# A change to a kernel

A Trainium2 kernel in raw Bass. Each change is traced through the code before it is run; then its result is given, and at the end why.

## The inputs

From the reference program:

~~~python
D_MODEL = 1024
BATCH = 1
SEQ = 512
DEPTH = 2
ATT_HEADS = 8
ATT_HEAD_DIM = 64
ATT_WIDTH = ATT_HEADS * ATT_HEAD_DIM
DILATED_PATTERNS = ((128, 1), (512, 4), (2048, 16))
ATT_BLOCK = 128
ROPE_THETA = 500000.0
ROPE_DIM = ATT_HEAD_DIM // 4
MLSTM_HEADS = 4
MLSTM_HEAD_DIM = 128
MLSTM_WIDTH = MLSTM_HEADS * MLSTM_HEAD_DIM
MLSTM_CHUNK = 64
CONV_WIDTH = 4
FORGET_BIAS = 3.0
D_FF = 4 * D_MODEL
NORM_EPS = 1e-6
COL_AQ = 0
COL_AK = COL_AQ + ATT_WIDTH
COL_AV = COL_AK + ATT_WIDTH
COL_MQ = COL_AV + ATT_WIDTH
COL_MK = COL_MQ + MLSTM_WIDTH
COL_MV = COL_MK + MLSTM_WIDTH
COL_MO = COL_MV + MLSTM_WIDTH
COL_MI = COL_MO + MLSTM_WIDTH
COL_MF = COL_MI + MLSTM_HEADS
COL_GA = COL_MF + MLSTM_HEADS
COL_GB = COL_GA + D_MODEL
D_IN = COL_GB + D_MODEL
DEPTH_2 = 1
SSD_HEADS = 16
SSD_HEAD_DIM = 64
SSD_INNER = SSD_HEADS * SSD_HEAD_DIM
SSD_GROUPS = 2
SSD_STATE = 128
SSD_CONV_DIM = SSD_INNER + 2 * SSD_GROUPS * SSD_STATE
SSD_CHUNK = 128
ATT_KV_HEADS = 2
IDX_HEADS = 4
def setup_inputs(seed=0):
    out = dict(first_inputs(seed))
    for name, value in second_inputs(seed + 1).items():
        if name != "x":
            out[name + "_2"] = value
    return out
def setup_inputs(seed=0):
    import zlib
    import numpy as np
    out = dict(_drawn_inputs(seed))
    spreads = {}
    factors = {'conv_b': 3.061}
    for name, (base, spread) in spreads.items():
        noise = np.random.default_rng([zlib.crc32(name.encode()), seed]).standard_normal(out[name].shape)
        drawn = base * np.exp(spread * noise) if base else spread * noise
        out[name] = jnp.asarray(drawn.astype(out[name].dtype))
    for name, factor in factors.items():
        out[name] = (out[name] * factor).astype(out[name].dtype)
    return out
~~~

## The kernel

This version passes the check below. Parts that the changes do not touch are left out, as marked.

~~~python
import math
from contextlib import ExitStack
import numpy as np
import concourse.bass as bass
from concourse import mybir
F32 = mybir.dt.float32
F32R = mybir.dt.float32r
I32 = mybir.dt.int32
ACT = mybir.ActivationFunctionType
ALU = mybir.AluOpType
AX = mybir.AxisListType
P = 128
T = 512
TT = T // P
D = 1024
KD = D // P
DEPTH = 2
EPS = 1e-6
BIG = 1e30
SLOT = 2048
UC = SLOT // KD
UT = UC // P
ARENA = 25728
HEADS, HD = 8, 64
MH, MD = 4, 128
CONV = 4
DFF = 4 * D
AQ, AK, AV, MQ, MK, MV, MO = (512 * i for i in range(7))
# ... lines 29 to 33 left out
ROPE_THETA, ROPE_DIM = 500000.0, HD // 4
# ... lines 35 to 46 left out
FF2 = 2816
TOPK = 128
# ... lines 49 to 55 stand in the diff
C_END = C_CNT + len(WINDOWS) * 16
def up32(n):
    return (n + 31) // 32 * 32
def constants():
    c = np.zeros((P, C_END), np.float32)
# ... lines 61 to 73 stand in the diff
    for b in range(TT):
        dist = i[:, None] - i[None, :] + (TT - 1 - b) * P
        n = sum(((dist >= 0) & (dist % dil == 0) & (dist <= win)).astype(int) for win, dil in PATTERNS)
# ... lines 77 to 83 stand in the diff
        c[:, C_CNT + 16 * g:C_CNT + 16 * (g + 1)] = 1.0 / np.minimum(np.arange(1, 17), w)
    return c
class Stage:
    side, begin, budget = None, 0, 0
    def __init__(self, k, name, prev):
        self.k, self.name, self.prev, self.ends = k, name, prev, []
        self.base = dict(k.tallies.get(name, {}))
    def beside(self, side, begin, budget):
        self.side, self.begin, self.budget = side, begin, budget
# ... lines 93 to 95 left out
    def side_pe(self, pe, n, steps):
        if self.side:
            self.side.emit_pe(pe, self.share(n + 1, steps))
    def side_out(self, who, eng, n, steps):
        if self.side:
            self.side.emit_out(who, eng, self.share(n, steps))
    def sem(self, name):
        key = f"{self.name}_{name}"
        if key not in self.k.named:
            self.k.named[key] = self.k.new_sem(key)
        return self.k.named[key]
    def at(self, name, n):
        return self.sem(name), n + self.base.get(name, 0)
    def tally(self):
        return {}
    def settle(self):
        total = self.k.tallies.setdefault(self.name, {})
        for name, n in self.tally().items():
            total[name] = total.get(name, 0) + n
    def join(self, eng):
        for p in self.prev:
            for s, v in p.ends:
                eng.wait_ge(s, v)
    def sp(self, e): pass
# ... lines 120 to 122 left out
class Kern:
    def __init__(self, nc, ctx):
        self.nc, self.ctx, self.named, self.tallies, self.tiles = nc, ctx, {}, {}, {}
        self.top = (nc.sbuf_base + 31) // 32 * 32
    def new_sem(self, name):
        return self.ctx.enter_context(self.nc.semaphore(name))
    def at(self, name, off, cols, dt=F32, parts=P):
        assert off + cols <= self.arena_words, (name, off, cols)
        key = name, off, cols, dt, parts
        if key not in self.tiles:
            same = sum(1 for known in self.tiles if known[0] == name)
            self.tiles[key] = self.nc.alloc_sbuf_tensor_at(f"{name}_{same}" if same else name, [parts, cols], dt,
                                                           offset=self.arena + 4 * off)
        return self.tiles[key]
# ... lines 137 to 142 left out
    def const(self, c):
        return self.cst[:, c:c + P]
    def col(self, c):
        return self.pall[:, c:c + 1]
# ... lines 147 to 168 left out
def load_unit(k, sp, u0, du, src, cols):
    slot = k.slot(u0)
    if not (isinstance(du, int) and u0 + du < 2):
        sp.wait_ge(k.split, du * CHUNKS + (u0 - 1) * CHUNKS)
    n = src.shape[1]
    dst = k.wraw[:, slot * SLOT:slot * SLOT + n * cols].rearrange("p (k n) -> p k n", n=cols)
# ... lines 175 to 248 left out
class Hand(Stage):
    ACC, SUMS, RSTD = 5, 6, 7
    def __init__(self, k, prev, tile, w, at, rstd, seed=KD - 1):
        super().__init__(k, "hand", prev)
        self.tile, self.w, self.rstd, self.seed = tile, w, rstd, seed
        self.order = [t for t in range(KD) if t != seed]
        self.sq = [k.at(f"hand_square{t}", at + t * T, T)[:, :] for t in range(KD)]
        self.acc = self.sq[seed]
        self.diag = self.sq[self.order[1]]
        self.ahead = None
        self.ends = [self.at("rstd", 1), self.at("recip", 1)]
# ... lines 260 to 266 left out
        act.activation(self.k.hh(t), self.x(t), ACT.Copy, scale=self.w(t)).then_inc(self.sem("hi"), 1)
# ... lines 268 to 275 left out
    def add(self, dve, n):
        t, ps = self.order[n], self.k.ps[:, self.ACC, :]
        dve.wait_ge(*self.at("squared", max(t, self.seed) + 1))
        if n:
            dve.wait_ge(*self.at("added", n))
        out = self.acc if n == KD - 2 else ps
        dve.tensor_tensor(out, ps, self.sq[t], ALU.add).then_inc(self.sem("added"), 1)
# ... lines 283 to 305 left out
    def act(self, act):
# ... lines 307 to 311 left out
        act.activation(k.root[:, 0:TT], k.ps[:, self.SUMS, 0:TT], ACT.Sqrt, bias=k.eps[:, 0:1],
                       scale=1.0 / D).then_inc(self.sem("root"), 1)
# ... lines 314 to 325 left out
class TwoNorms(Hand):
    FIRST, ACC2 = 5, 4
    def __init__(self, k, prev, tile, w, w1, w1sq, at, rstd):
        super().__init__(k, prev, tile, w, at, rstd)
        self.w1, self.w1sq = w1, w1sq
        self.acc2, self.diag2 = self.sq[self.order[0]], self.sq[self.order[2]]
        self.r1, self.r2 = k.stat[:, 0:TT], k.stat[:, TT:2 * TT]
        self.m2, self.root2 = k.stat[:, 2 * TT:3 * TT], k.stat[:, 3 * TT:4 * TT]
# ... lines 334 to 336 left out
        t, ps = self.order[n], self.k.ps[:, self.ACC2, :]
# ... lines 338 to 362 left out
    def act(self, act):
# ... lines 364 to 368 left out
        act.activation(k.root[:, 0:TT], k.ps[:, self.SUMS, 0:TT], ACT.Sqrt, bias=k.eps[:, 0:1],
                       scale=1.0 / D).then_inc(self.sem("root"), 1)
        act.wait_ge(*self.at("first", 3))
        act.activation(self.root2, self.m2, ACT.Sqrt, bias=k.eps[:, 0:1], scale=1.0 / D)\
# ... lines 373 to 391 left out
    def __init__(self, k, hand):
        super().__init__(k, "first_norm", [])
        self.hand = hand
        self.ends = [hand.at("normed", KD)]
# ... lines 396 to 402 left out
class LastNorm(Hand):
    SUMS, SLOTS = 7, 3
    def __init__(self, k, prev, tile, w, at):
        super(Hand, self).__init__(k, "hand", prev)
        self.tile, self.w = tile, w
        self.sq = [k.at(f"last_square{t}", at + t * T, T)[:, :] for t in range(self.SLOTS)]
        self.acc = k.at("last_sum", at + self.SLOTS * T, T)[:, :]
        self.ends = [self.at("recip", 1)]
    def tile_act(self, act, t):
# ... lines 412 to 416 left out
        act.activation(self.x(t), self.x(t), ACT.Copy, scale=self.w(t)).then_inc(self.sem("hi"), 1)
# ... lines 418 to 422 left out
    def add(self, dve, t):
        dve.wait_ge(*self.at("squared", t + 1))
        if t > 1:
            dve.wait_ge(*self.at("added", t - 1))
        dve.tensor_tensor(self.acc, self.acc, self.sq[(t - 1) % self.SLOTS], ALU.add).then_inc(self.sem("added"), 1)
    def act(self, act):
        k = self.k
        act.activation(k.eps[:, 4:5], k.eps[:, 0:1], ACT.Sqrt)
        act.wait_ge(*self.at("sums", 1))
# ... lines 432 to 439 stand in the diff
        super().__init__(k, name, prev)
        self.units, self.jobs, self.pieces = [], [], []
        self.pos = {"pe": 0, "act": 0, "dve": 0}
        self.joined = set()
        self.early = self.posts = 0
        self.hand, self.before, self.hooks = hand, before, {}
# ... lines 446 to 448 left out
    def unit(self, src, kt, cols, xh, xl, jobs):
# ... lines 450 to 454 left out
        for job in jobs:
            job.n, job.u, job.kt, job.cols, job.xh, job.xl = len(self.jobs), u, kt, cols, xh, xl
            job.last, job.lead, job.chunked = job is jobs[-1], lead, short and job is jobs[0]
            if job.n < 4:
                job.need = [*job.need, self.before.tile(job.n)]
# ... lines 460 to 481 left out
    def ends_at(self, upto=None):
        n = sum(1 for job in self.jobs if upto is None or job.end <= upto)
        ends = [self.at(f"bank{b}", (n + 3 - b) // 4) for b in range(min(4, n))]
        return ends + [self.posted(self.jobs[n - 1])] if self.jobs[n - 1].posts else ends
    def read(self, job):
        return self.at(f"bank{job.n % 4}", job.n // 4 + 1)
    def posted(self, job):
        return self.at("post", job.posts)
    def sp(self, sp):
# ... lines 491 to 494 left out
        if who not in self.joined:
            self.joined.add(who)
            self.join(eng)
    def done(self, eng, job):
        if job.last:
            eng.wait_ge(self.k.unit_used, job.u + 1)
        else:
            eng.wait_ge(*self.at("job", job.early))
    def lead_pe(self, pe, jobs):
        k = self.k
        for job in jobs:
# ... lines 506 to 508 left out
                [k.unit_used if job.last else self.sem("job") for job in jobs])
# ... lines 510 to 520 left out
    def step_pe(self, pe, job, t, i):
# ... lines 522 to 524 left out
        if job.chunked and t in (None, t0) and i and parts(i, job.cols) > parts(i - 1, job.cols):
# ... lines 526 to 538 left out
        else:
            _, t1, off, width, pitch = job.tm
# ... lines 541 to 550 left out
            mm.then_inc(k.unit_used if job.last else self.sem("job"), 1)
    def emit_out(self, who, eng, upto):
        while self.pos[who] < len(self.jobs) and self.jobs[self.pos[who]].end <= upto:
# ... lines 554 to 556 left out
            if job.who == who:
                self.done(eng, job)
                job.evac(eng, job.n % 4).then_inc(self.sem(f"bank{job.n % 4}"), 1)
            if who == "act":
                if job.last and not job.lead and job.u + 2 < self.k.units:
                    hi_unit(self.k, eng, job.u + 2, 0)
# ... lines 563 to 568 stand in the diff
        self.jobs, self.upto = jobs, upto or len(jobs.pieces)
        self.ends = [e for p in prev for e in p.ends] + jobs.ends_at(ends or upto)
    def pe(self, pe):
        self.jobs.emit_pe(pe, self.upto)
    def act(self, act):
        self.jobs.emit_out("act", act, self.upto)
# ... lines 575 to 615 stand in the diff
        self.q, self.kk, self.v, self.mask, self.yhi, self.ylo, self.bias = q, kk, v, mask, yhi, ylo, bias
        self.ns = k.at(f"{name}_negscores", ns, 2 * T)
# ... lines 618 to 622 left out
        self.ends = [self.at("lo", self.pairs)]
        self.steps = 3 * (self.N + 3)
    PROBS, TURNED, ROW = TT * (TT + 1) // 2 * P, 13 * P, 3 * P
# ... lines 626 to 636 left out
    def pe(self, pe):
        k = self.k
        self.join(pe)
        for n in range(self.N + 3):
# ... lines 641 to 663 left out
            if 0 <= m < self.N:
                for j in range(2):
# ... lines 666 to 671 left out
                    tr.then_inc(self.sem("turned"), 1)
# ... lines 673 to 706 left out
    def act(self, act):
        k = self.k
        self.join(act)
        for n in range(self.N + 3):
# ... lines 711 to 728 left out
            if 0 <= m < self.N:
                p, i = divmod(m, TT)
                for j in range(2):
# ... lines 732 to 735 left out
                    dst = self.pt[:, a:a + (i + 1) * self.ROW].rearrange("p (b q) -> p b q", q=self.ROW)
# ... lines 737 to 739 left out
class Conv(Stage):
    def __init__(self, k, name, prev, src, dst, tiles, wcol, bcol, jobs, ahead):
        super().__init__(k, name, prev)
        self.src, self.dst, self.tiles, self.wcol, self.bcol = src, dst, tiles, wcol, bcol
        self.jobs, self.ahead = jobs, 2 * ahead
        self.ends = [self.at("silu", tiles)]
# ... lines 746 to 751 left out
        job = self.jobs[t]
        return self.side.posted(job) if job.post else self.side.read(job)
    def act(self, act):
        k = self.k
        self.join(act)
        for p in range(0, self.tiles + self.ahead, 2):
            if p < self.tiles:
                self.side.emit_out("act", act, self.jobs[p + 1].end)
            for t in range(p, min(p + 2, self.tiles)):
                act.wait_ge(*self.ready(t))
                act.activation(self.dst[:, t * T:(t + 1) * T], self.tap(t, 0), ACT.Identity,
                               bias=k.col(self.bcol + t), scale=k.col(self.wcol + t))\
# ... lines 764 to 792 left out
    def __init__(self, k, name, prev, tmp, out, w, pre, also=None):
        super().__init__(k, name, prev)
        self.also = also
        self.tmp, self.out, self.w, self.pre = tmp, out, w, pre
        self.ends = [self.at("step", 11)]
# ... lines 798 to 839 left out
    def __init__(self, k, name, prev, rows, p0, n, out):
        super().__init__(k, name, prev)
        self.rows, self.p0, self.n, self.out = rows, p0, n, out
        self.ends = [self.at("cols", 1)]
# ... lines 844 to 851 left out
        tr.then_inc(self.sem("turned"), 1)
# ... lines 853 to 857 left out
    def __init__(self, k, name, prev, sp, g8):
        super().__init__(k, name, prev)
        self.spf, self.g8 = sp, g8
        self.ends = [self.at("emt", 1)]
# ... lines 862 to 869 left out
        tr.then_inc(self.sem("rows"), 1)
# ... lines 871 to 907 left out
        act.activation(k.acol[:, 16:32], k.ps[:, 7, 0:16], ACT.Exp).then_inc(self.sem("emt"), 1)
# ... lines 909 to 914 left out
        self.conv = conv
        self.qk, self.v, self.mo, self.yhi, self.ylo, self.ncol = qk, v, mo, yhi, ylo, ncol
# ... lines 917 to 923 left out
        self.ends = [self.at("lo", MH), self.at("hi", MH)]
# ... lines 925 to 983 left out
        st = k.stat
# ... lines 985 to 1092 left out
    def __init__(self, k, name, hand, before, g, merged):
        super().__init__(k, name, [hand], hand, before)
        self.g, self.merged, self.gated, self.rstd = g, merged, 0, hand.rstd
        self.users = [None] * 4
        self.final = {}
    def tally(self):
        return {**super().tally(), "gated": self.gated}
    def gate(self, wgate, half, bias=None, free=()):
        k = self.k
        self.gates = []
# ... lines 1103 to 1118 left out
    def up(self, wup, kt, y, half, add, need=(), free=()):
# ... lines 1120 to 1145 left out
    def __init__(self, k, name, prev, x, hi, lo, upto, tile, part=None):
        super().__init__(k, name, prev)
        self.x, self.hi, self.lo, self.upto, self.tile = x, hi, lo, upto, tile
        self.t0 = part.upto if part else 0
        if part:
            self.base = part.base
        self.ends = [self.at("lo", upto)]
# ... lines 1153 to 1169 left out
    def __init__(self, k, name, prev, w, x, xh, xl, read):
        super().__init__(k, name, prev)
        self.read = read
        self.w, self.x, self.xh, self.xl = w, x, xh, xl
        self.u0 = units(k, 4)
        self.ends = [self.at("added", 8)]
# ... lines 1176 to 1223 left out
    def __init__(self, k, prev, hand, lead, free, src, n, fhi, flo, scr):
        super().__init__(k, "up", prev)
        self.rstd, self.lead, self.free = hand.rstd, hand if lead else None, free
        self.src, self.n, self.fhi, self.flo = src, n, fhi, flo
        self.r = scr[0]
        self.f = scr[1]
        self.u0 = units(k, n)
        self.ends = [self.at("lo", n), self.at("hi", n)]
        self.banks = [self.at("r", n)]
# ... lines 1233 to 1303 left out
    def __init__(self, k, name, hand, free, src, n, fhi, flo, scr):
        super().__init__(k, name, [hand])
        self.lead, self.rstd, self.free = hand, hand.rstd, free
        self.src, self.n, self.fhi, self.flo = src, n, fhi, flo
        self.r, self.f = scr[0][:, :], scr[1][:, :]
        self.u0 = units(k, 2 * n)
        self.ends = [self.at("lo", n), self.at("hi", n)]
        self.banks = [self.at("a", n), self.at("b", n)]
# ... lines 1312 to 1373 left out
class Down(Stage):
    hand = None
    def __init__(self, k, name, prev, up, src, n, fhi, flo):
        super().__init__(k, name, prev)
        self.up = up
        self.src, self.n, self.fhi, self.flo = src, n, fhi, flo
        self.u0 = units(k, n)
        self.ends = [self.at("added", 8)]
# ... lines 1382 to 1385 left out
    def sp(self, sp):
# ... lines 1387 to 1454 left out
class Params(Stage):
    def __init__(self, k, name, sets, norm, at):
        super().__init__(k, name, [])
        self.sets, self.norm = sets, norm
        self.prow = [k.at(f"{name}_rows{i}", at + i * P, P) for i in range(len(sets))]
        self.nrow = k.at(f"{name}_norm", at + len(sets) * P, P)
        self.ends = [self.at("cols", 1 + len(sets) + 2 + DEPTH)]
    def turn_norm(self, pe):
        k = self.k
        pe.transpose(k.ps[:, 7, 0:KD], self.nrow[0:KD, :], k.const(C_ID)[0:KD, 0:KD])\
          .then_inc(self.sem("turned"), 1)
    def norm_dve(self, dve):
        k = self.k
        dve.wait_ge(*self.at("turned", 1))
        dve.tensor_copy(k.first[:, :], k.ps[:, 7, 0:KD]).then_inc(self.sem("cols"), 1)
    def turn(self, pe):
        k = self.k
        pe.wait_ge(*self.at("landed", 16 * sum(len(rows) for rows, _ in self.sets)))
# ... lines 1473 to 1475 left out
        tr.then_inc(self.sem("turned"), 1)
    def dve(self, dve):
        k = self.k
        dve.wait_ge(*self.at("turned", 2))
        for i, (_, dst) in enumerate(self.sets):
            dve.tensor_copy(dst, k.ps[:, 7, i * P:i * P + NPC]).then_inc(self.sem("cols"), 1)
        dve.wait_ge(*self.at("cols", 1 + len(self.sets)))
# ... lines 1483 to 1486 left out
        for l in range(DEPTH):
            a = l * NPC + B1 + 24
            dve.tensor_scalar(k.hbias[:, l * 20:l * 20 + 20], k.pall[:, a:a + 20], 0.5, None, ALU.mult)\
               .then_inc(self.sem("cols"), 1)
class Loads(Stage):
    def __init__(self, k, name, prev, params, angles, table, units):
        super().__init__(k, name, prev)
# ... lines 1494 to 1507 stand in the diff
        self.bcasts = bcasts
        self.ends = [self.at("landed", 16 * len(bcasts))]
    def tally(self):
        return {"landed": 16 * len(self.bcasts)}
    def act(self, act):
        for dst, src in self.bcasts:
            act.dma_start(dst, src).then_inc(self.sem("landed"), 16)
class Fill(Stage):
    def __init__(self, k, name, prev, fills):
        super().__init__(k, name, prev)
        self.fills = fills
        self.ends = [self.at("filled", len(fills))]
# ... lines 1520 to 1525 left out
class Setup(Stage):
    def __init__(self, k, name, prev, x, params, loads):
        super().__init__(k, name, prev)
        self.x, self.params, self.loads = x, params, loads
        self.xtm = k.at("setup_x", 0, TT * D)
        self.ends = [loads.at("table", 16)]
    def tile(self, t):
        return self.at("fm_dve" if t % 2 else "fm_act", t // 2 + 1)
    def pe(self, pe):
        k = self.k
        pe.wait_ge(*self.loads.at("identity", 32))
        self.params.turn_norm(pe)
        for t in range(TT):
            pe.wait_ge(*self.at(f"x{t}", 16))
            for c in range(KD):
                if t == 0 and c == KD - 1:
                    pe.wait_ge(*self.params.at("cols", 1))
                tr = pe.transpose(k.ps[:, c, t * P:(t + 1) * P],
                                  self.xtm[:, t * D + c * P:t * D + (c + 1) * P], k.const(C_ID))
                if t == TT - 1:
                    tr.then_inc(self.sem("turned"), 1)
    def act(self, act):
# ... lines 1548 to 1552 left out
        act.wait_ge(*self.params.at("cols", 1))
        for c in range(0, KD, 2):
            act.wait_ge(*self.at("turned", c + 1))
# ... lines 1556 to 1559 left out
        for t in range(KD):
            self.hand.square(act, t)
        self.hand.ahead = 2
# ... lines 1563 to 1568 stand in the diff
            dve.tensor_copy(k.xT[:, c * T:(c + 1) * T], k.ps[:, c, :]).then_inc(self.sem("fm_dve"), 1)
        dve.wait_ge(*self.params.at("cols", 1))
        for t in range(4):
            self.hand.lo(dve, t)
        self.hand.last_dve(dve)
class Angles(Stage):
# ... lines 1575 to 1582 stand in the diff
        sp.dma_start(self.posi[:, :], self.positions.broadcast_to([P, T])).then_inc(self.sem("pos"), 16)
    def dve(self, dve):
# ... lines 1585 to 1608 left out
class Rotary(Stage):
    def __init__(self, k, name, prev, angles):
        super().__init__(k, name, prev)
        self.rs, self.rc = angles.w[2], angles.w[3]
        self.ends = [self.at("cos", 1)]
    def act(self, act):
        k = self.k
        self.join(act)
        act.activation(k.sin[:, :], self.rs[:, :], ACT.Sin).then_inc(self.sem("sines"), 1)
        act.activation(k.cos[:, :], self.rc[:, :], ACT.Sin).then_inc(self.sem("sines"), 1)
    def dve(self, dve):
        k = self.k
        dve.wait_ge(*self.at("sines", 2))
        dve.tensor_scalar(k.cos[:, :], k.cos[:, :], k.cst[:, C_MSK:C_MSK + 1], k.cst[:, C_UNM:C_UNM + 1],
                          ALU.mult, ALU.add).then_inc(self.sem("cos"), 1)
class DtPrep(Stage):
    STEPS = 8
    def __init__(self, k, name, prev, rows, s):
        super().__init__(k, name, prev)
        self.rows, self.s = rows, s
        self.ends = [self.at("scan", 10), self.at("exps", 3)]
    def pe(self, pe):
# ... lines 1631 to 1636 left out
        tr.then_inc(self.sem("rows"), 1)
# ... lines 1638 to 1655 left out
    def dve(self, dve):
# ... lines 1657 to 1659 left out
        dve.memset(self.rows[:, T:2 * T], 0.0).then_inc(self.sem("clear"), 1)
# ... lines 1661 to 1664 left out
        dve.wait_ge(*self.at("rows", 1))
        dve.tensor_copy(self.rows[0:SH, 0:T], k.ps[0:SH, 4, :]).then_inc(step, 1)
# ... lines 1667 to 1683 left out
class SsdPrep(Stage):
    def __init__(self, k, name, prev, conv, c, xs, bt, cb):
        super().__init__(k, name, prev)
        self.conv, self.c, self.xs, self.bt, self.cb = conv, c, xs, bt, cb
        self.ends = [self.at("tm_act", 5), self.at("tm_dve", 5), self.at("cb", 2)]
# ... lines 1689 to 1699 left out
            tr.then_inc(self.sem("turned"), 1)
# ... lines 1701 to 1709 left out
    def tm(self, c):
# ... lines 1711 to 1738 left out
        self.c, self.xs, self.bt, self.cb, self.rows, self.s, self.sz = c, xs, bt, cb, rows, s, sz
# ... lines 1740 to 1745 left out
        self.ends = [self.at("normed", TT)]
# ... lines 1747 to 1888 left out
    def __init__(self, k, name, prev, y, wcol, yhi, ylo):
        super().__init__(k, name, prev)
        self.y, self.wcol, self.yhi, self.ylo = y, wcol, yhi, ylo
        self.ends = [self.at("lo", KD)]
# ... lines 1893 to 1903 left out
            tr.then_inc(self.sem("turned"), 1)
# ... lines 1905 to 1925 left out
    def __init__(self, k, name, prev, u, a, b, pooled, wsrc, w, scol, yhi, ylo):
        super().__init__(k, name, prev)
        self.u, self.ab, self.pooled, self.wsrc, self.w = u, (a, b), pooled, wsrc, w
        self.scol, self.yhi, self.ylo = scol, yhi, ylo
        self.ends = [self.at("lo", len(WINDOWS))]
# ... lines 1931 to 1983 left out
class Keys:
    def __init__(self, ends):
        self.ends = ends
class Dup(Stage):
    def __init__(self, k, name, prev, pairs):
        super().__init__(k, name, prev)
        self.pairs = pairs
        self.ends = [self.at("copied", 16 * len(pairs))]
    def act(self, act):
        self.join(act)
        for dst, src in self.pairs:
            act.dma_start(dst, src).then_inc(self.sem("copied"), 16)
class Select(Stage):
    def __init__(self, k, name, prev, qi, ki, wi, r, sc, m8):
        super().__init__(k, name, prev)
        self.qi, self.ki, self.wi, self.r, self.sc, self.m8 = qi, ki, wi, r, sc, m8
        self.ends = [self.at("mask", TT - 1)]
# ... lines 2001 to 2070 left out
class Store(Stage):
    def __init__(self, k, name, prev, norm, out):
        super().__init__(k, name, prev)
        self.norm, self.out = norm, out
        self.y = k.at("store_y", 0, TT * D)
    def pe(self, pe):
        k = self.k
        for t in range(TT):
            for c in range(KD):
# ... lines 2080 to 2087 left out
                if c % 4 == 3:
                    tr.then_inc(self.sem("turned"), 1)
# ... lines 2090 to 2093 left out
    def act(self, act):
        k = self.k
        self.join(act)
        for t in range(TT):
            act.wait_ge(*self.at("turned", 2 * t + 1))
            act.activation(self.half(t, 0), k.ps[:, 2 * t, :], ACT.Copy, scale=k.rtok[:, t:t + 1])\
               .then_inc(self.sem("low"), 1)
    def dve(self, dve):
        k = self.k
        self.join(dve)
        for t in range(TT):
            dve.wait_ge(*self.at("turned", 2 * t + 2))
            dve.tensor_scalar(self.half(t, 1), k.ps[:, 2 * t + 1, :], k.rtok[:, t:t + 1], None, ALU.mult)\
               .then_inc(self.sem("high"), 1)
    def sp(self, sp):
        for t in range(TT):
            sp.wait_ge(*self.at("low", t + 1))
            sp.wait_ge(*self.at("high", t + 1))
            sp.dma_start(self.out[0, t * P:(t + 1) * P, :], self.y[:, t * D:(t + 1) * D])\
              .then_inc(self.sem("stored"), 16)
        sp.wait_ge(*self.at("stored", 16 * TT))
# ... lines 2115 to 2118 left out
def rows_of(w, l, a, n):
    return w[bass.ds(l, 1), a:a + n * P].rearrange("l (a p) -> (l a) p", p=P)
# ... lines 2121 to 2143 left out
NPC = 104
NMIX, CW, CB, MN, NMLP, B1, B2 = 0, 8, 40, 48, 52, 60, 88
S_FIN1, S_N1, S_CW, S_CB, S_SN, S_PS, S_N2, S_FIN2 = 0, 8, 16, 64, 76, 84, 88, 96
def adder(k, st):
    def add(cls, *a, prev=None, **kw):
        stage = cls(k, *a[:1], st[-1:] if prev is None else prev, *a[1:], **kw)
        stage.settle()
        st.append(stage)
        return stage
    return add
def first_steps(k, A, table, st):
    sets = []
    for l in range(DEPTH + 1):
        if l < DEPTH:
            rows = [(rows_of(A["norm_mix_w"], l, 0, 8), NMIX, 8),
# ... lines 2159 to 2161 left out
                    (rows_of(A["b_in"], l, GA, 16), B2, 16)]
        else:
            rows = [(A["final_norm_w"].rearrange("(a p) -> a p", p=P), S_FIN1, 8),
                    (rows_of(A["norm1_w_2"], 0, 0, 8), S_N1, 8),
                    (A["conv_w_2"][0].rearrange("j (a p) -> (j a) p", p=P), S_CW, 48),
                    (rows_of(A["conv_b_2"], 0, 0, 12), S_CB, 12), (rows_of(A["ssd_norm_w_2"], 0, 0, 8), S_SN, 8),
# ... lines 2168 to 2175 stand in the diff
    st += [loads, setup]
    return setup, angles, params
def norm_col(k, l, c):
    return lambda t: k.col(l * NPC + c + t)
def first_layer(k, l, A, st, before, setup, angles, params):
    add = adder(k, st)
    o_qk, o_v = 0, 4096
# ... lines 2183 to 2185 left out
    o_ya = up32(o_cv + 8 * (T + CONV - 1))
    o_scr = o_ya + 4096
    o_vb = o_scr + 6144
    c0 = l * NPC
    qk = k.at("qk", o_qk, 8 * T)
    v = k.at("v", o_v, TT * 512)
    mv = k.at("mv", o_mv, TT * MH * (MD + 1))
    mo = k.at("mo", o_mo, 4 * T)
    cv = k.at("conv_in", o_cv, 8 * (T + CONV - 1))
    mqk = k.at("conv_out", o_qk, 8 * T)
    vb = k.at("token_bias", o_vb, 520)
    rstd = k.at("rstd", 25184, T)[:, :]
# ... lines 2198 to 2203 stand in the diff
                              20480, rstd)
    hand.settle()
    st += [hand] if l else [params, hand]
    spread = add(Spread, "spread", [(vb[:, a:a + n], A["b_in"][l:l + 1, c:c + n].broadcast_to([P, n]))
                                        for a, c, n in ((0, MV, 512), (512, MI, 8))])
    mv4 = mv[:, :].rearrange("p (t h d) -> p t h d", h=MH, d=MD + 1)
    cv3 = cv[:, :].rearrange("p (t w) -> p t w", w=T + CONV - 1)
    fill = add(Fill, "fill", [(mv[:, :].rearrange("p (g d) -> p g d", d=MD + 1)[:, :, MD:MD + 1], 1.0),
                              (cv3[:, :, 0:CONV - 1], 0.0)], prev=[])
    w_in = A["w_in"]
    g, merged = k.at("gate", o_scr + Mlstm.SCRATCH, 4 * T), k.at("merged", o_cv, 8 * T)
    side = Branches(k, "side", hand, before, g, merged)
    if l == 0:
        side.prev = [hand, params]
    def plain(c0, cols, jobs):
        return side.unit(weight(w_in, l, 0, D, c0, cols), KD, cols, k.hh, k.hl, jobs)
    def scaled(dst, c, post=None, waits=()):
        def evac(dve, bank):
            for s, n in waits:
# ... lines 2223 to 2230 stand in the diff
            return dve.tensor_tensor(dst, k.ps[:, bank, :].rearrange("p (t f) -> p t f", t=2),
                                     k.rtok[:, 2 * half:2 * half + 2].unsqueeze(2).broadcast_to([P, 2, UC]), ALU.mult)
        return Job("dve", evac, tm=(2 * half, 2 * half + 2, 0, UC, UC))
    def conv_in(t):
        a = t * (T + CONV - 1) + CONV - 1
        return biased(cv[:, a:a + T], t, B1 + 12 + t)
    def values(j, half):
        def evac(dve, bank):
            for s, n in spread.ends:
                dve.wait_ge(s, n)
            bias = vb[:, j * UC:(j + 1) * UC].rearrange("p (h d) -> p h d", d=MD)
# ... lines 2242 to 2248 left out
    def out_gate(t, waits=()):
        dst = mo[:, t * T:(t + 1) * T]
        return scaled(dst, t, lambda act: act.activation(
            dst, dst, ACT.Tanh, scale=0.5, bias=k.hbias[:, l * 20 + t:l * 20 + t + 1]), waits)
    g8 = k.small[:, 0:32]
    grows = k.at("input_forget_rows", o_mo + 3 * T, T)
    def gate_out(dve, cols):
        for s, n in spread.ends:
            dve.wait_ge(s, n)
# ... lines 2258 to 2265 stand in the diff
        grows[0:8, :], k.ps[0:8, bank, :], rstd[0:8], ALU.mult), c=0, rows=8)])
    for j in range(2):
        qkv_at = plain(AV + j * UC, UC, [att_values(j, 0), att_values(j, 1)])
    for j in range(4):
        plain(MQ + j * UC, UC, [conv_in(2 * j), conv_in(2 * j + 1)])
# ... lines 2271 to 2274 left out
    def tiles(x):
        return lambda i: x[:, i * T:(i + 1) * T]
    def gate(n, half, free):
        gcol, b0 = ((GA, 4), (GB, 12))[n]
        side.gate(lambda c: weight(w_in, l, 0, D, gcol + c, UC), half,
                  bias=lambda t: k.hbias[:, l * 20 + b0 + t:l * 20 + b0 + t + 1], free=free)
    def up(n, half, need, free):
        w, y = (("w_proj_att", ya), ("w_proj_mlstm", yb))[n]
        side.up(lambda c, cols: weight(A[w], l, 0, 512, c, cols), 4, (tiles(y[0]), tiles(y[1])), half, n > 0,
                need=need, free=free)
# ... lines 2285 to 2287 left out
    rest = add(Rest, "to_gates", side, gates_at + BESIDE1["turn"], gates_at, prev=[])
    at = gates_at + BESIDE1["turn"]
    if l == 0:
        rotary = Rotary(k, "rotary", [angles], angles)
# ... lines 2292 to 2296 left out
        -1.0, None, ALU.mult))
    at = forget.beside(side, at, BESIDE1["forget"])
# ... lines 2299 to 2318 stand in the diff
    mlstm.mo_ready = [side.posted(side.jobs[-1])]
    gate(0, 1, ())
    up(0, 1, (), ())
    gate(1, 0, ())
    up(1, 0, mlstm.ends, ())
# ... lines 2324 to 2329 left out
    at = mlstm.beside(side, at, BESIDE1["mlstm"])
# ... lines 2331 to 2342 left out
    before = proj
    for half in range(2):
# ... lines 2345 to 2348 left out
        before = add(Down, "down", up, lambda j, i, half=half: weight(
            A["w_ff2"], l, i * 256 + (half * DFF // 2 + j * 256), 256, 0, D), 8, *f)
    return before
def second_layer(k, A, out, st, before):
    add = adder(k, st)
    l = 0
    c0 = DEPTH * NPC
# ... lines 2356 to 2358 left out
    o_scr = o_c + 12 * T
# ... lines 2360 to 2367 left out
    rows = k.at("s_rows", o_rows, 2 * T)
    sm = k.at("s_small", o_small, 576)
    s, at = {}, 0
# ... lines 2371 to 2378 left out
    before.hand = hand = TwoNorms(k, [before], before.tile, lambda t: k.fw[:, t:t + 1],
                                  lambda t: k.col(c0 + S_FIN1 + t), lambda t: k.fw[:, KD + t:KD + t + 1], 20480, rstd)
# ... lines 2381 to 2402 left out
    side = Branches(k, "side", hand, before, g, merged)
    def plain(c0, cols, jobs):
        return side.unit(weight(w_in, l, 0, D, c0, cols), KD, cols, k.hh, k.hl, jobs)
    def silu_z(j, half):
        def evac(act, bank):
# ... lines 2408 to 2413 left out
    def scaled(dve, dst, bank, p=slice(0, P), scale=1.0):
        return dve.scalar_tensor_tensor(dst, k.ps[p, bank, :], scale, rstd[p], ALU.mult, ALU.mult)
    def copy(dst, c, scale=1.0):
# ... lines 2417 to 2428 left out
        for sem, n in spread.ends:
# ... lines 2430 to 2454 left out
    side.hooks = {4: [hand.sums], 8: [hand.spread]}
# ... lines 2456 to 2462 left out
    at = dt_at + BESIDE2["turn"]
# ... lines 2464 to 2466 left out
        for sem, n in spread.ends:
# ... lines 2468 to 2470 left out
    at = dt.beside(side, at, BESIDE2["dt"])
# ... lines 2472 to 2474 left out
    at = decay.beside(side, at, BESIDE2["decay"])
    conv = add(Conv, "conv", xbc, c, 12, c0 + S_CW, c0 + S_CB, xbc_jobs, 1, prev=[fill])
    at = conv.beside(side, at, BESIDE2["conv"])
    prep = add(SsdPrep, "prep", conv, c, xs, bt, cb, prev=[decay])
    assert xbc_jobs[-1].end <= at < z_at
    at = prep.beside(side, at, z_at - at)
    both = Dup(k, "dup_keys", [Keys(keys)], [(ki[HD:P, :], ki[0:HD, :])])
    both.settle()
    ssd = add(Ssd, "ssd", c, xs, bt, cb, rows, s, sz, o_scr, z_jobs, both, prev=[prep, decay])
    at = ssd.beside(side, z_at, BESIDE2["ssd"])
# ... lines 2485 to 2487 left out
    at = ssd_out.beside(side, at, q_at + 2 * UT * KD // 2 - at)
# ... lines 2489 to 2492 left out
        for half in range(2):
# ... lines 2494 to 2506 left out
    at = sel.beside(side, at, BESIDE2["select"])
# ... lines 2508 to 2510 left out
    att = add(Attention, "att", lambda h: q[h % 2 * HD:(h % 2 + 1) * HD, h // 2 * T:(h // 2 + 1) * T],
              lambda h: kd[h // 4][h % 2 * HD:(h % 2 + 1) * HD, :],
              lambda b, h: v[:, b * P + h // 4 * HD:b * P + (h // 4 + 1) * HD],
              lambda i: sel.score(i) if i else k.const(C_QK), o_scr, o_scr + 12 * T, yahi, yalo)
# ... lines 2515 to 2591 left out
~~~

## The check

Each version is built for the chip and then run in the instruction-level simulator with its race detector on. The run must end, and the outputs must be finite and agree with the reference within bounds. A version can fail by a data race, a semaphore race, a deadlock, NaN or inf, wrong values, a read of memory that it has not written, or a refusal by the build. The simulator fills memory that was never written with NaN and refuses most reads of bytes that still belong to an earlier tile. The race detector takes semaphore waits and drains, with what follows from them, as order. Queue order serves between TensorE's matmuls and transposes, except in the row-tile case below; on another engine it does not order a compute instruction's write after an earlier compute instruction's read, whatever the distance. It also counts as data races, when nothing orders them, two engines on one PSUM bank and 32-partition quadrant, reads included; two matmuls from different row tiles of one tiling mode into one bank and quadrant; and two Pool instructions in which different Q7 cores both read or both write the same 16 partitions, the cores being counted from each operand's start partition. A wait on an engine's compute instruction covers its earlier compute instructions. Most reads of SBUF or PSUM bytes last written under another tensor's name are refused, padding included.

## Change 1, to the kernel above

~~~diff
--- before.py
+++ after.py
@@ -49,7 +49,7 @@
 TAKEN = -3e38
 WINDOWS = (2, 4, 8, 16)
 C_ID, C_ONE = 0, P
-C_ROT, C_QK, C_ST, C_KEEP, C_PAT = (P + 8 + P * i for i in range(5))
+C_QK, C_ST, C_KEEP, C_PAT = (P + 8 + P * i for i in range(4))
 C_INV = C_PAT + TT * P
 C_MSK, C_UNM = C_INV + 1, C_INV + 2
 C_CNT = C_INV + 3
@@ -61,13 +61,6 @@
     i = np.arange(P)
     c[:, C_ID:C_ID + P] = np.eye(P)
     c[:, C_ONE:C_ONE + 8] = 1.0
-    half = ROPE_DIM // 2
-    for p in range(P):
-        d = p % HD
-        if d < half:
-            c[p + half, C_ROT + p] = -1.0
-        elif d < ROPE_DIM:
-            c[p - half, C_ROT + p] = 1.0
     c[:, C_QK:C_QK + P] = np.where(i[None, :] > i[:, None], BIG, 0.0)
     c[:, C_ST:C_ST + P] = np.where(i[:, None] > i[None, :], BIG, 0.0)
     c[:, C_KEEP:C_KEEP + P] = i[:, None] <= i[None, :]
@@ -77,7 +70,8 @@
         c[:, C_PAT + b * P:C_PAT + (b + 1) * P] = np.where(n > 0, -np.log(np.maximum(n, 1)), BIG)
     d = i % HD
     inv = np.float32(ROPE_THETA) ** (-np.arange(0, ROPE_DIM, 2, dtype=np.float32) / np.float32(ROPE_DIM))
-    c[:, C_INV] = np.where(d < ROPE_DIM, inv[d % half], 0.0)
+    half = ROPE_DIM // 2
+    c[:, C_INV] = np.where(d < ROPE_DIM, np.where(d < half, -inv[d % half], inv[d % half]), 0.0)
     c[:, C_MSK] = d < ROPE_DIM
     c[:, C_UNM] = d >= ROPE_DIM
     for g, w in enumerate(WINDOWS):
@@ -432,8 +426,9 @@
         act.activation(k.root[:, 0:TT], k.ps[:, self.SUMS, 0:TT], ACT.Sqrt, bias=k.eps[:, 0:1],
                        scale=1.0 / D).then_inc(self.sem("root"), 1)
 class Job:
-    def __init__(self, who, evac, c=None, tm=None, need=(), rows=P, post=None):
+    def __init__(self, who, evac, c=None, tm=None, need=(), rows=P, post=None, move=None):
         self.who, self.evac, self.c, self.tm, self.need, self.rows, self.post = who, evac, c, tm, need, rows, post
+        self.move = move
 class Jobs(Stage):
     PIECE = 6
     def __init__(self, k, name, prev, hand, before):
@@ -563,6 +558,9 @@
                 if job.post:
                     eng.wait_ge(*self.read(job))
                     job.post(eng).then_inc(self.sem("post"), 1)
+                if job.move:
+                    eng.wait_ge(*self.posted(job))
+                    job.move(eng)
 class Rest(Stage):
     def __init__(self, k, name, prev, jobs, upto=None, ends=None):
         super().__init__(k, name, prev)
@@ -575,41 +573,45 @@
     def dve(self, dve):
         self.jobs.emit_out("dve", dve, self.upto)
 class Rope(Stage):
-    def __init__(self, k, name, prev, qk, t1, t2, gates):
+    UNITS = 4
+    def __init__(self, k, name, prev, qk, swapped):
         super().__init__(k, name, prev)
-        self.qk, self.t1, self.t2, self.gates = qk, t1, t2, gates
-        self.ends = [self.at("turned", 8)]
+        self.qk, self.swapped = qk, swapped
+        self.ends = [self.at("turned", self.UNITS)]
     def tally(self):
-        return {"cos": 8, "swapped": 8, "sin": 8, "turned": 8}
+        return {"swapped": 64 * self.UNITS, "cos": self.UNITS, "sin": self.UNITS, "turned": self.UNITS}
+    def move(self, j):
+        half, w = ROPE_DIM // 2, slice(2 * j * T, (2 * j + 2) * T)
+        def issue(act):
+            for h in (0, HD):
+                act.dma_start(self.swapped[h:h + half, w], self.qk[h + half:h + 2 * half, w])\
+                   .then_inc(self.sem("swapped"), 16)
+                act.dma_start(self.swapped[h + half:h + 2 * half, w], self.qk[h:h + half, w])\
+                   .then_inc(self.sem("swapped"), 16)
+        return issue
     def pe(self, pe):
-        k = self.k
-        self.join(pe)
-        for t in range(8):
-            if t == 2:
-                pe.wait_ge(*self.gates.at("emt", 1))
-            if t >= 4:
-                pe.wait_ge(*self.at("sin", t - 3))
-            pe.matmul(k.ps[:, 4 + t % 4, :], k.const(C_ROT), self.qk[:, t * T:(t + 1) * T],
-                      start=True, stop=True).then_inc(self.sem("swapped"), 1)
-            self.side_pe(pe, t, 8)
+        self.side_pe(pe, 0, 1)
     def dve(self, dve):
         k = self.k
         self.join(dve)
-        for t in range(8):
-            self.side_out("dve", dve, t, 8)
-            scale = -HD ** -0.5 if t < 4 else 1.0
-            a, b = (x[:, t % 2 * T:(t % 2 + 1) * T] for x in (self.t1, self.t2))
-            tile = self.qk[:, t * T:(t + 1) * T]
-            dve.scalar_tensor_tensor(a, tile, scale, k.cos[:, :], ALU.mult, ALU.mult)\
+        both = lambda x: x.unsqueeze(1).broadcast_to([P, 2, T])
+        for j in range(self.UNITS):
+            self.side_out("dve", dve, j, self.UNITS)
+            scale = -HD ** -0.5 if j < self.UNITS // 2 else 1.0
+            w = slice(2 * j * T, (2 * j + 2) * T)
+            tiles, swapped = (x[:, w].rearrange("p (a b) -> p a b", b=T) for x in (self.qk, self.swapped))
+            if j == 0:
+                dve.wait_ge(*self.at("swapped", 64 * self.UNITS))
+            dve.scalar_tensor_tensor(tiles, tiles, scale, both(k.cos[:, :]), ALU.mult, ALU.mult)\
                .then_inc(self.sem("cos"), 1)
-            dve.wait_ge(*self.at("swapped", t + 1))
-            dve.scalar_tensor_tensor(b, k.ps[:, 4 + t % 4, :], scale, k.sin[:, :], ALU.mult, ALU.mult)\
+            dve.scalar_tensor_tensor(swapped, swapped, scale, both(k.sin[:, :]), ALU.mult, ALU.mult)\
                .then_inc(self.sem("sin"), 1)
-            dve.wait_ge(*self.at("cos", t + 1))
-            dve.wait_ge(*self.at("sin", t + 1))
-            dve.tensor_tensor(tile, a, b, ALU.add).then_inc(self.sem("turned"), 1)
+            dve.wait_ge(*self.at("cos", j + 1))
+            dve.wait_ge(*self.at("sin", j + 1))
+            dve.tensor_tensor(tiles, tiles, swapped, ALU.add).then_inc(self.sem("turned"), 1)
+        self.side_out("dve", dve, 1, 1)
     def act(self, act):
-        self.side_out("act", act, 7, 8)
+        self.side_out("act", act, 1, 1)
 class Attention(Stage):
     def __init__(self, k, name, prev, q, kk, v, mask, scr, ns, yhi, ylo, bias=None):
         super().__init__(k, name, prev)
@@ -1494,14 +1496,14 @@
         self.params, self.angles, self.table, self.units = params, angles, table, units
     def sp(self, sp):
         k, p = self.k, self.params
-        sp.dma_start(k.cst[:, 0:C_ROT], self.table[:, 0:C_ROT]).then_inc(self.sem("identity"), 16)
+        sp.dma_start(k.cst[:, 0:C_QK], self.table[:, 0:C_QK]).then_inc(self.sem("identity"), 16)
         sp.dma_start(p.nrow[0:KD, :], p.norm).then_inc(self.sem("identity"), 16)
         load_unit(k, sp, 0, 0, *self.units[0])
         for prow, (rows, _) in zip(p.prow, p.sets):
             for src, r, n in rows:
                 sp.dma_start(prow[r:r + n, :], src).then_inc(p.sem("landed"), 16)
         self.angles.loads(sp)
-        sp.dma_start(k.cst[:, C_ROT:C_INV], self.table[:, C_ROT:C_INV]).then_inc(self.sem("table"), 16)
+        sp.dma_start(k.cst[:, C_QK:C_INV], self.table[:, C_QK:C_INV]).then_inc(self.sem("table"), 16)
 class Spread(Stage):
     def __init__(self, k, name, prev, bcasts):
         super().__init__(k, name, prev)
@@ -1563,6 +1565,7 @@
     def dve(self, dve):
         k = self.k
         dve.memset(k.eps[:, :], EPS)
+        dve.memset(self.swapped, 0.0)
         self.params.norm_dve(dve)
         for c in range(1, KD, 2):
             dve.wait_ge(*self.at("turned", c + 1))
@@ -1575,8 +1578,8 @@
     def __init__(self, k, name, prev, positions, table, at):
         super().__init__(k, name, prev)
         self.positions, self.table = positions, table
-        self.posi = k.at("setup_positions", at, T, I32)
-        self.w = [k.at(f"setup_w{i}", at + (i + 1) * T, T) for i in range(4)]
+        self.posi = k.at("setup_positions", at[0], T, I32)
+        self.w = [k.at(f"setup_w{i}", a, T) for i, a in enumerate(at[1:])]
         self.ends = [self.at("step", 16)]
     def loads(self, sp):
         sp.dma_start(self.k.cst[:, C_INV:C_END], self.table[:, C_INV:C_END]).then_inc(self.sem("pos"), 16)
@@ -2168,8 +2171,8 @@
                     (rows_of(A["pool_scale_2"], 0, 0, 4), S_PS, 4), (rows_of(A["norm2_w_2"], 0, 0, 8), S_N2, 8),
                     (A["final_norm_w_2"].rearrange("(a p) -> a p", p=P), S_FIN2, 8)]
         sets.append((rows, k.pall[:, l * NPC:(l + 1) * NPC]))
-    angles = Angles(k, "angles", [], A["positions"], table, 14400)
-    params = Params(k, "all_params", sets, rows_of(A["norm_mix_w"], 0, 0, KD), 16960)
+    angles = Angles(k, "angles", [], A["positions"], table, (4096, 4608, 5120, 8224, 8736))
+    params = Params(k, "all_params", sets, rows_of(A["norm_mix_w"], 0, 0, KD), 19008)
     loads = Loads(k, "loads", [], params, angles, table, [(weight(A["w_in"], 0, 0, D, AQ, UC), UC)])
     setup = Setup(k, "setup", [], A["x"], params, loads)
     params.free = setup.tile(KD - 1)
@@ -2198,6 +2201,9 @@
     tmp = k.at("softplus_tmp", o_scr, 512)
     k.gr = k.at("gate_rows", o_scr + Mlstm.H_AT, 3 * T)
     k.gm = k.at("gate_maxima", o_mo + 2 * T, T)
+    swapped = k.at("rope_swapped", o_ya, 8 * T)
+    if l == 0:
+        setup.swapped = swapped[:, :]
     ya = [k.at(f"ya_{p}", o_ya + i * 2048, 2048, F32R) for i, p in enumerate(("hi", "lo"))]
     yb = [k.at(f"yb_{p}", o_qk + i * 2048, 2048, F32R) for i, p in enumerate(("hi", "lo"))]
     before.hand = hand = Hand(k, [before], before.tile, norm_col(k, l, NMIX) if l else lambda t: k.first[:, t:t + 1],
@@ -2223,8 +2229,10 @@
                 dve.wait_ge(s, n)
             return dve.tensor_tensor(dst, k.ps[:, bank, :], rstd, ALU.mult)
         return Job("dve", evac, c=c % UT, post=post)
-    def biased(dst, c, bcol):
-        return scaled(dst, c, lambda act: act.activation(dst, dst, ACT.Identity, bias=k.col(c0 + bcol)))
+    def biased(dst, c, bcol, move=None):
+        job = scaled(dst, c, lambda act: act.activation(dst, dst, ACT.Identity, bias=k.col(c0 + bcol)))
+        job.move = move
+        return job
     def att_values(j, half):
         def evac(dve, bank):
             dst = v[:, :].rearrange("p (t f) -> p t f", t=TT)[:, 2 * half:2 * half + 2, j * UC:(j + 1) * UC]
@@ -2258,8 +2266,10 @@
         return dve.tensor_tensor(
             g8.rearrange("p (t f) -> p t f", f=8), cols.rearrange("p (t f) -> p t f", f=8),
             vb[:, 512:520].unsqueeze(1).broadcast_to([P, TT, 8]), ALU.add)
+    rope = Rope(k, "rope", [], qk, swapped)
     for j in range(4):
-        qk_at = plain(AQ + j * UC, UC, [biased(qk[:, t * T:(t + 1) * T], t, B1 + t) for t in (2 * j, 2 * j + 1)])
+        qk_at = plain(AQ + j * UC, UC, [biased(qk[:, t * T:(t + 1) * T], t, B1 + t, rope.move(j) if t % 2 else None)
+                                        for t in (2 * j, 2 * j + 1)])
     side.hooks = {1: [params.turn], 4: [hand.sums], 8: [hand.spread]} if l == 0 else \
         {1: [hand.sums], side.jobs[2].end: [hand.spread]}
     gates_at = plain(MI, 8, [Job("dve", lambda dve, bank: dve.tensor_tensor(
@@ -2299,20 +2309,21 @@
     gates = add(Gates, "decay", spf, g8)
     at = gates.beside(side, at, BESIDE1["gates"])
     rest = add(Rest, "to_rope", side, max(at, qkv_at), qk_at, prev=[])
-    t1, t2 = k.at("rope_cos", o_scr, 2 * T), k.at("rope_sin", o_scr + 2 * T, 2 * T)
-    rope = add(Rope, "rope", qk, t1, t2, gates, prev=[rest, setup, rotary] if l == 0 else [rest])
+    rope.prev = [rest, setup, rotary] if l == 0 else [rest]
+    rope.settle()
+    st.append(rope)
     at = rope.beside(side, max(at, qkv_at), BESIDE1["rope"])
     def head(x, t0):
         return lambda h: x[h % 2 * HD:(h % 2 + 1) * HD, (t0 + h // 2) * T:(t0 + h // 2 + 1) * T]
     att = add(Attention, "att", head(qk, 0), head(qk, 4), lambda b, h: v[:, b * 512 + h * HD:b * 512 + (h + 1) * HD],
               lambda i: k.cst[:, C_PAT + (TT - 1 - i) * P:C_PAT + TT * P], o_scr, o_mo, *ya,
-              bias=lambda p: k.col(c0 + B1 + 8 + p), prev=[rope, Keys(side.ends_at(qkv_at))])
+              bias=lambda p: k.col(c0 + B1 + 8 + p), prev=[rope, gates, Keys(side.ends_at(qkv_at))])
     at = att.beside(side, at, BESIDE1["att"])
     conv = Conv(k, "conv", [att], cv, mqk, 8, c0 + CW, c0 + CB, cv_jobs, 4)
     conv.settle()
     st.append(conv)
     at = conv.beside(side, at, BESIDE1["conv"])
-    mlstm = Mlstm(k, "mlstm", [att, gates], conv, mqk, mv, mo, [], o_scr, o_v, *yb, c0 + MN)
+    mlstm = Mlstm(k, "mlstm", [att], conv, mqk, mv, mo, [], o_scr, o_v, *yb, c0 + MN)
     gate(0, 0, att.ends)
     up(0, 0, att.ends, conv.ends)
     plain(MO + UC, UC, [out_gate(2, [mlstm.at("spread", MH)]), out_gate(3)])
~~~

### Trace

1. The hunks in order.
- Constants: `C_ROT` goes; `C_QK` becomes 136, and later columns move down by 128.
- The rotation matrix is no longer built.
- `C_INV` is negated for d < 8.
- `Job` gains `move`.
- `emit_out` on act waits `posted(job)`, then calls `job.move`.
- `Rope` loses its matmuls into banks 4–7, `t1`/`t2`, the wait on `gates` "emt" and the PE join. It gains ACT-queue SBUF-to-SBUF DMAs from `qk` to `swapped` on "swapped", and in-place DVE ops over 4 units.
- `Loads` splits the table at `C_QK`.
- `Setup.dve` gains `memset(self.swapped, 0.0)`.
- `Angles` takes five offsets.
- Angles moves to 4096…8736 and Params to 19008.
- `swapped` is `rope_swapped` at `o_ya`, 4096 words.
- `biased` passes `move`.
- `rope` is built early; odd q/k jobs carry `rope.move(j)`.
- `rope.settle()` comes later. `att.prev` gains `gates`; `mlstm.prev` loses it.

2. Sign and values. The old matmul computes lhsT.T @ qk with `c[p + half, C_ROT + p] = -1`, so out[p] = −qk[p+8] for d < 8 and out[p] = +qk[p−8] for 8 ≤ d < 16. The new DMAs give `swapped[h:h+8] = qk[h+8:h+16]` and `swapped[h+8:h+16] = qk[h:h+8]`, without a sign. The negated inverse frequency gives sin(−θ) = −sinθ and cos unchanged, so the product is the same. The range reduction in `Angles.dve` is left out, so its handling of negative angles cannot be traced. Scale: j < 2 covers tiles 0–3 (q), j = 2, 3 covers tiles 4–7, as the old `t < 4` did. The algebra agrees.

3. Semaphore "swapped". Each `move(j)` issues 2 × 2 DMAs at 16, so 64 per unit and 256 per layer. `tally` gives 256. `rope` is built before `settle`, so the base is 0 in layer 0 and 256 in layer 1, and the waits are 256 and 512. Can layer 1 increments meet the wait for 256? Layer 1 moves follow q/k jobs that depend on layer 0's output, which follows layer 0's rope. Each wait is the full count of all DMAs that can be in flight, so only one set of increments meets it.

4. Move against its source. `eng.wait_ge(*self.posted(job))` precedes the DMAs. The odd job's post follows the even job's post on act, and a wait on an engine's compute instruction covers its earlier compute instructions, so tiles 2j and 2j+1 are both biased. The DVE overwrite of `tiles` comes after the wait for all 256 at j = 0, so every DMA read of `qk` has ended. Can that wait block for ever? The moves are emitted with jobs 1, 3, 5, 7, which end by `qk_at`; `rest` emits up to `max(at, qkv_at)` before rope. No cycle arises.

5. Memset against the DMA writes in layer 0. The memset has no increment. After it, `norm_dve` increments "cols", and `Setup.act` has `act.wait_ge(*self.params.at("cols", 1))`. That wait covers the earlier memset and precedes the moves on act. The write-after-write is ordered.

6. Placement. `o_ya = up32(o_cv + 8 * 515)`; the line for `o_cv` is left out. Taking the shapes in sequence (v 4096–6144, mv 2064 words to 8224, mo 2048 to 10272, cv 4120) gives o_ya = 14400, which matches the old Angles offset and the new 8224. Then `swapped` spans 14400–18496. Params moves to 19008–19520, clear of it and below `hand_square` at 20480. `posi`, w0, w1 lie in `v` (4096–5632); w2, w3 lie in `mo` (8224–9248). Whether `att_values` writes of `v` follow the Angles DVE steps depends on stage order in lines left out. `gate_maxima` starts at 8224 + 1024 = 9248, just past w3. No overlap among `swapped`, Params, `hand_square`, the Angles buffers and `gate_maxima`.

7. `Rope.dve`, layer 0. j = 0: op 1 scales `tiles` in place, op 2 reads and writes all 128 partitions of `swapped[:, 0:1024]`, op 3 waits "cos" 1 and "sin" 1 before adding. j = 2 uses columns 2048–3072 with waits 3 and 3; j = 3 uses 3072–4096 with 4 and 4. Units are disjoint. Both SBUF inputs start at partition 0, and the broadcast step of 0 is on a source. Partitions 0–15 and 64–79 come from the DMAs, the rest from the memset, all under `rope_swapped`. Layer 0 reads only its own bytes.

8. Who owns those bytes in layer 1? `ya = [k.at(f"ya_{p}", o_ya + i * 2048, 2048, F32R) ...]` covers the same 4096 words: `ya_hi` is columns 0–2047 of `swapped`, `ya_lo` columns 2048–4095. `*ya` goes to `Attention` as `yhi, ylo`, its outputs, which `side.up` then reads as `tiles(y[0])`, full 128-partition tiles. So layer 0's attention, after rope, rewrites these bytes under `ya_hi` and `ya_lo`. The only memset is in `Setup.dve`, bound by `if l == 0: setup.swapped = swapped[:, :]`, and runs once. `fill` covers only `mv` and `cv3`. In layer 1 the DMAs rewrite 32 partitions only. Op 2 at j = 0 then reads partitions 16–63 and 80–127 of `rope_swapped`, last written under `ya_hi` or under a later tile at those offsets, such as the MLP's `flo`. That `k.sin` is 0 there (`C_INV` is 0 for d ≥ 16) would cancel finite values, but the check refuses most reads of bytes last written under another tensor's name, this one included. This read is refused, whatever the schedule.

9. Layer 1 moves against earlier users of the `o_ya` bytes. They follow q/k matmuls fed by `hand`, which follows `Down`; act joins `hand` through `side.prev`. Readers of `ya` and the MLP buffers precede `Down`'s end. The order holds by that chain.

10. Removed waits. The "emt" wait on PE guarded banks 6–7 against `gates`; attention now joins `gates` on its engines. `mlstm.prev = [att]`: att's ends follow its join of `gates`, so the order carries through. The PE join in rope covered `setup` (table) and `rotary`; `att.pe` joins rope's "turned" 4, which follows the DVE join of both. Old rope act emitted side share (7, 8); it now emits the whole share on act and DVE, matching `side_pe(pe, 0, 1)`. Could act stall DVE? Act's posts wait on DVE evacs emitted by the final `side_out`, and rope's DVE ops wait on nothing act emits in this stage.

11. `Loads`: columns 0–136 hold identity and ones, on "identity" at 32 as before. `C_QK:C_INV` stays on "table". The counts are unchanged.

12. Weighing. The riskiest layer 0 places, the memset order (step 5) and the shared semaphore (step 3), close on printed lines. The moved Angles buffers rest on unseen order and would at most be a possible race. The stale read in step 8 is certain on every schedule. The forecast is that layer 0 runs through and the simulator refuses layer 1's first `scalar_tensor_tensor` on `swapped`.

Verdict before the run: it reads memory that it has not written, or goes out of bounds (chance of passing: 6 in 100).

### Result

The version read memory that it had not written, or went out of bounds.

~~~text
RuntimeError: Attempt to read data for sbuf tensor rope_swapped_88 (id: 45) accessed memory that's potentially conflicting with
  - ff_lo_124 (line 128, 
~~~

## Trying a fix

Step 8 found this fault. The refused tensor, `rope_swapped_88`, is `swapped`; `ff_lo_124` is the later tile that step names as `flo`. One repair is to keep `Rope.dve` to partitions 0-15 and 64-79, which the DMAs refresh in each layer; elsewhere the sine term is zero.

~~~diff
--- before.py
+++ after.py
@@ -578,7 +578,7 @@
         super().__init__(k, name, prev)
         self.qk, self.swapped = qk, swapped
-        self.ends = [self.at("turned", self.UNITS)]
+        self.ends = [self.at("turned", 2 * self.UNITS)]
     def tally(self):
-        return {"swapped": 64 * self.UNITS, "cos": self.UNITS, "sin": self.UNITS, "turned": self.UNITS}
+        return {"swapped": 64 * self.UNITS, "cos": self.UNITS, "sin": 2 * self.UNITS, "turned": 2 * self.UNITS}
     def move(self, j):
         half, w = ROPE_DIM // 2, slice(2 * j * T, (2 * j + 2) * T)
@@ -605,9 +605,14 @@
             dve.scalar_tensor_tensor(tiles, tiles, scale, both(k.cos[:, :]), ALU.mult, ALU.mult)\
                .then_inc(self.sem("cos"), 1)
-            dve.scalar_tensor_tensor(swapped, swapped, scale, both(k.sin[:, :]), ALU.mult, ALU.mult)\
-               .then_inc(self.sem("sin"), 1)
+            rows = [slice(h, h + ROPE_DIM) for h in (0, HD)]
+            for r in rows:
+                sines = k.sin[r, :].unsqueeze(1).broadcast_to([ROPE_DIM, 2, T])
+                dve.scalar_tensor_tensor(swapped[r, :, :], swapped[r, :, :], scale, sines, ALU.mult, ALU.mult)\
+                   .then_inc(self.sem("sin"), 1)
             dve.wait_ge(*self.at("cos", j + 1))
-            dve.wait_ge(*self.at("sin", j + 1))
-            dve.tensor_tensor(tiles, tiles, swapped, ALU.add).then_inc(self.sem("turned"), 1)
+            dve.wait_ge(*self.at("sin", 2 * j + 2))
+            for r in rows:
+                dve.tensor_tensor(tiles[r, :, :], tiles[r, :, :], swapped[r, :, :], ALU.add)\
+                   .then_inc(self.sem("turned"), 1)
         self.side_out("dve", dve, 1, 1)
     def act(self, act):
~~~

Every partition of `swapped` that is read now comes from the same layer's four DMAs per unit. The cosine operation still scales all partitions, and the other rows need no sum. Each unit gives two "sin" and two "turned" increments, matched by the waits, `ends` and `tally`, 8 per layer. Inputs start together at 0 or 64. What remains is a fault hidden in layer 1 or later, or wrong values from the angle reduction. Chance of passing: 77 in 100.

The patched version passed the check.

The run confirms that the narrowed reads close the fault and that the new counts agree; it was not run on a chip. This is a cure: each byte of `swapped` that is read was written in the same layer, by the DMAs or by the sine operation on their data. Each unit gives up one whole sine operation and one whole sum for two of each. The zero sine elsewhere rests on left-out lines of `Angles.dve`. `dve.memset(self.swapped, 0.0)` remains, though no printed line needs its zeros.

## Why change 1 failed

The deciding rule is the check's: most reads of bytes last written under another tensor's name are refused, and this vector-engine read is one of them. The original kernel had no such buffer, since the `C_ROT` matmul wrote all 128 partitions of PSUM before the vector engine read them.

Harm on a chip is not settled (not run). In the failing version the stale bytes cancel only if they are finite and `k.sin` is exactly 0 for d ≥ 16. `C_INV` is 0 there, but `Angles.dve` is left out.

The trace in hindsight. The forecast was right. Step 8 decided it. The message shows the later tile that step 8 allowed for, not `ya_hi`; it does not confirm unit j = 0.

Step 6 is false in "mv 2064 words to 8224": 6144 + 2064 = 8208, and 8224 follows only after rounding up to 32. The guess o_ya = 14400 is unaffected.

Steps 2, 6, 9 and 10 rested on left-out lines. The patched version keeps negative angles, the moved Angles buffers and the removed waits, so the simulator accepts them. The trace named no second fault, and the patched version showed none.

To carry over. When a change adds a buffer that is initialised once, partly rewritten in each layer and read whole, list every tile placed on the same arena words between layers. Where one of them has been written, check that the next layer rewrites under the buffer's name every byte there that it reads, before it reads it.
